# A change to a kernel

A Trainium2 kernel in raw Bass. Each change is traced through the code before it is run; then its result is given, and at the end why.

## The inputs

From the reference program:

~~~python
D_MODEL = 1024
BATCH = 1
SEQ = 512
DEPTH = 1
GRID_W = 64
CTX_LEN = 256
HG_HEADS = 4
HG_DK = 128
HG_DV = 128
HG_KEY = HG_HEADS * HG_DK
HG_VAL = HG_HEADS * HG_DV
HG_CHUNK = 64
ATT_HEADS = 8
ATT_KV_HEADS = 2
ATT_HEAD_DIM = 64
ATT_GROUPS = ATT_HEADS // ATT_KV_HEADS
ATT_Q = ATT_HEADS * ATT_HEAD_DIM
ATT_KV = ATT_KV_HEADS * ATT_HEAD_DIM
Q_BLOCK = 128
ROPE_AXIS_DIM = ATT_HEAD_DIM // 2
ROPE_THETA = 10000.0
N_EXPERTS = 16
EC_CAPACITY_FACTOR = 2
EXPERT_FF = 1024
IN_SPLITS = (HG_KEY, HG_KEY, HG_KEY, HG_VAL, HG_VAL, ATT_Q, ATT_KV, ATT_KV, D_MODEL, D_MODEL)
IN_COLS = 3 * HG_KEY + 2 * HG_VAL + ATT_Q + 2 * ATT_KV + 2 * D_MODEL
N_MOD = 6
NORM_EPS = 1e-6
HEAD_DIM = 64
N_ATTN_HEADS = 8
N_KV_GROUPS = 2
HEADS_PER_GROUP = N_ATTN_HEADS // N_KV_GROUPS
ATTN_WIDTH = N_ATTN_HEADS * HEAD_DIM
CONV_WIDTH = D_MODEL - ATTN_WIDTH
KV_WIDTH = N_KV_GROUPS * HEAD_DIM
N_BRANCH = 3
CMP_BLOCK = 32
CMP_STRIDE = 16
CMP_HIDDEN = 4 * HEAD_DIM
SEL_BLOCK = 64
WINDOW = 512
def setup_inputs(seed=0):
    out = dict(first_inputs(seed))
    for name, value in second_inputs(seed + 1).items():
        if name != "x":
            out[name + "_2"] = value
    return out
def setup_inputs(seed=0):
    import zlib
    import numpy as np
    out = dict(_drawn_inputs(seed))
    spreads = {}
    factors = {'ctx': 4.917,
     'b_mod': 3.23,
     'hg_norm_g': 3.653,
     'q_norm_g': 8.0,
     'k_norm_g': 8.0,
     'g_mix_norm_2': 3.026,
     'g_q_2': 8.0,
     'g_k_2': 8.0,
     'b_cmp1_2': 8.0,
     'b_cmp2_2': 30.916,
     'g_out_2': 4.507,
     'g_ffn_norm_2': 4.195}
    for name, (base, spread) in spreads.items():
        noise = np.random.default_rng([zlib.crc32(name.encode()), seed]).standard_normal(out[name].shape)
        drawn = base * np.exp(spread * noise) if base else spread * noise
        out[name] = __import__('jax').numpy.asarray(drawn.astype(out[name].dtype))
    for name, factor in factors.items():
        out[name] = (out[name] * factor).astype(out[name].dtype)
    return out
~~~

## The kernel

This version passes the check below. Parts that the changes do not touch are left out, as marked.

~~~python
from contextlib import ExitStack
import numpy as np
import concourse.bass as bass
from concourse import mybir
F32 = mybir.dt.float32
F32R = mybir.dt.float32r
U8 = mybir.dt.uint8
U32 = mybir.dt.uint32
ALU = mybir.AluOpType
ACT = mybir.ActivationFunctionType
AX = mybir.AxisListType.X
STAGE = 99
NS = 8
LEVELS = [64, 32, 16, 8, 4, 2, 1]
EPS = 1e-6
class Queue:
    def __init__(self, eng, sem, chain):
        self.eng, self.sem, self.chain, self.n, self.seen = eng, sem, chain, 0, {}
    def wait(self, *tokens):
        for t in tokens:
            if t is not None and self.seen.get(t[0].name, 0) < t[1]:
                self.seen[t[0].name] = t[1]
                self.eng.wait_ge(t[0], t[1])
    def __call__(self, fn, *tokens):
        self.wait(*tokens)
        if self.chain and self.n:
            self.wait((self.sem, self.n))
        fn(self.eng).then_inc(self.sem, 1)
        self.n += 1
        return (self.sem, self.n)
    @property
    def last(self):
        return (self.sem, self.n) if self.n else None
def program(nc, d, out):
    with ExitStack() as ctx:
        def sem(name):
            return ctx.enter_context(nc.semaphore(name))
        class Region:
            def __init__(self, tensor, lo, hi):
                self.tensor, self.at, self.hi = tensor, lo, hi
            def take(self, shape, dt):
                size = mybir.dt.size(dt)
                count = int(np.prod(shape[1:]))
                words = -(-count * size // 4)
                assert self.at + words <= self.hi, (shape, self.at, self.hi)
                a = self.tensor[0:shape[0], self.at:self.at + words]
                self.at += words
                if dt != F32:
                    a = a.bitcast(dt)
                if len(shape) > 2:
                    names = "abcdef"[:len(shape) - 1]
                    a = a.rearrange(f"p ({' '.join(names)}) -> p {' '.join(names)}", **dict(zip(names, shape[1:])))
                return a
        ND = 18552
        keep = ctx.enter_context(nc.sbuf_tensor("keep", [128, 9728], F32))
        KEEP, TOP = 4096, 9728
        def sb(name, shape, dt=F32, at=None):
            if at is None:
                return ctx.enter_context(nc.sbuf_tensor(name, shape, dt))
            if isinstance(at, ExitStack):
                return at.enter_context(nc.sbuf_tensor(name, shape, dt))
            return at.take(shape, dt)
        V = Queue(nc.vector, sem("s_v"), True)
        A = Queue(nc.scalar, sem("s_a"), True)
        G = Queue(nc.gpsimd, sem("s_g"), True)
        PE = Queue(nc.tensor, sem("s_pe"), False)
        SP = Queue(nc.sync, sem("s_sp"), False)
        PS = ctx.enter_context(nc.psum_tensor("PS", [128, 8 * 512], F32))
        released = [None] * 8
        class Banks:
            def __init__(self, lo, hi):
                self.lo, self.hi, self.at = lo, hi, lo
            def take(self, n=1):
                if self.at + n > self.hi:
                    self.at = self.lo
                b = self.at
                self.at = b + n if b + n < self.hi else self.lo
                for i in range(b, b + n):
                    assert released[i] != "held", "bank still held"
                    PE.wait(released[i])
                    released[i] = "held"
                return PS[:, b * 512:(b + n) * 512], (b, n)
            def free(self, key, tok):
                for i in range(key[0], key[0] + key[1]):
                    released[i] = tok
        banks = Banks(0, 8)
        def dma(q, dst, src, s, *tokens):
            q.wait(*tokens)
            q.eng.dma_start(dst, src).then_inc(s, 16)
            return (s, 16)
        ring = sb("ring", [128, NS, 2048])
        slot_sem = [sem(f"s_w{i}") for i in range(NS)]
        def cols(w, a, n):
            return (w[:, a:a + n].rearrange("(k p) n -> p k n", p=128), w.shape[0] // 128, n)
# ... lines 95 to 118 left out
        class Stream:
            def __init__(self):
                self.loaded, self.got, self.freed = 0, 0, 0
                self.pos, at = [], 0
                for _, k, n in units:
                    self.pos.append(at)
                    at += 1 if k * n <= 2048 and k == 4 else 2
                self.pos.append(at)
                self.count, self.need = [0] * NS, []
                for i in range(len(units)):
                    s = self.pos[i] % NS
                    self.count[s] += 16
                    self.need.append((slot_sem[s], self.count[s]))
            def load(self, tok=None):
                read = self.pos[self.freed]
                while self.loaded < len(units) and self.pos[self.loaded + 1] - NS <= read:
                    i = self.loaded
                    SP.wait(tok)
                    nc.sync.dma_start(self.view(i), units[i][0]).then_inc(self.need[i][0], 16)
                    self.loaded += 1
            def view(self, i):
                _, k, n = units[i]
                a = ring[:, :, :].rearrange("p s n -> p (s n)")
                o = self.pos[i] % NS * 2048
                return a[:, o:o + k * n].rearrange("p (k n) -> p k n", k=k)
            def get(self, *queues):
                i = self.got
                assert i < self.loaded
                for q in queues or (PE,):
                    q.wait(self.need[i])
                self.got += 1
                return self.view(i)
            def done(self, tok=None):
                self.freed = self.got
                self.load(tok or PE.last)
        W = Stream()
        ident = sb("ident", [128, 128])
        ones = sb("ones", [128, 128])
        rows = sb("rows", [128, 2, 128])
        colA = sb("colA", [128, 128])
        colB = sb("colB", [128, 64])
        gb = sb("gb", [128, 8, 64])
        masks = sb("masks", [128, 14, 128], U8)
        small = [sem(f"s_c{i}") for i in range(8)]
        s_rows, s_gb = sem("s_rows"), sem("s_gb")
        t_ones = V(lambda e: e.memset(ones[:, :], 1.0))
        t_rows0 = V(lambda e: e.memset(rows[:, :, :], 0.0))
        n = 0
        for t, name, k in ((0, "c", 8), (0, "c_ctx", 8), (0, "norm1_g", 8), (0, "norm2_g", 8), (0, "final_norm_g", 8),
# ... lines 168 to 176 left out
            n += 1
        t_rows = (s_rows, 16 * n)
        t_ident = dma(A, ident[:, :], d["k_ident"], small[0])
        ngb = 0
        for i, (name, o) in enumerate((("q_norm_g", 0), ("k_norm_g", 0), ("g_q_2", 0), ("g_k_2", 0), ("g_k_2", 64),
                                       ("g_k_2", 128), ("b_cmp2_2", 0), ("b_cmp2_2", 64))):
            nc.scalar.dma_start(gb[:, i, :], d[name][o:o + 64].partition_broadcast(128)).then_inc(s_gb, 16)
# ... lines 184 to 191 left out
        AB = sb("AB", [128, 3, 8])
        hT = sb("hT", [128, 8, 768], at=hctx)
        dyn = sb("dyn1", [128, ND], at=phase)
        base = Region(dyn, 0, ND)
        mstage = sb("mstage", [128, 14, 128], at=base)
        t_mst = dma(A, mstage, d["k_masks"], small[1])
        PE.wait(t_ident, t_rows)
        def transpose(dst, src, k=128):
            return nc.tensor.transpose(dst, src, ident[0:k, 0:k])
        bk, key = banks.take()
        transpose(bk[:, 0:128], rows[:, 0, :])
        tk = PE(lambda e: transpose(bk[:, 128:192], rows[0:64, 1, :], 64))
        V(lambda e: e.tensor_copy(colA[:, :], bk[:, 0:128]), tk)
        t_col = V(lambda e: e.tensor_copy(colB[:, :], bk[:, 128:192]))
        banks.free(key, t_col)
        t_masks = V(lambda e: e.tensor_copy(masks[:, :, :], mstage), t_mst)
        SP.wait(t_rows)
        W.load()
        cc = colA[:, 0:16].rearrange("p (s k) -> p s k", s=2)
        tk = A(lambda e: e.activation(sil[:, :, :], cc, ACT.Sigmoid), t_col)
        t_sil = V(lambda e: e.tensor_tensor(sil[:, :, :], sil[:, :, :], cc, ALU.mult), tk)
        bmod = colA[:, 64:112]
        V(lambda e: e.memset(mrow[:, :], 0.0))
        def mod_products(row, free=None):
            bk, key = banks.take()
            w = W.get()
# ... lines 218 to 228 left out
        def mod_columns(j0, state):
            row, t = state
            bt, kt_ = banks.take()
            PE.wait(t)
            for j in range(4):
                mod_columns.read = PE(lambda e: transpose(bt[:, 128 * j:128 * j + 128], row[:, 128 * j:128 * j + 128]))
            o = modc[:, j0:j0 + 4, :]
            t = V(lambda e: e.tensor_reduce(o, bt.rearrange("p (j c x) -> p j x c", j=4, c=4)[:, :, 0:2, :], AX, ALU.add),
                  mod_columns.read)
            banks.free(kt_, t)
            return V(lambda e: e.tensor_tensor(o, o, bmod[:, j0:j0 + 4].unsqueeze(2).broadcast_to([128, 4, 2]), ALU.add))
        def inv_root(dst, src, scale):
            t = V(lambda e: e.tensor_scalar(dst, src, scale, EPS, ALU.mult, ALU.add))
            t = A(lambda e: e.activation(dst, dst, ACT.Sqrt), t)
            return V(lambda e: e.reciprocal(dst, dst), t)
        sem_dbg = [0]
        xt = sb("xt", [128, 6, 1024], at=base)
        mrow2 = sb("mrow2", [128, 512], at=base)
        V(lambda e: e.memset(mrow2[:, :], 0.0))
        sqj = sb("sqj", [128, 1024], at=base)
        s_x = sem("s_x")
        nc.gpsimd.dma_start(xt[:, 0:2, :], d["ctx"].rearrange("(t p) n -> p t n", p=128)).then_inc(s_x, 16)
        nc.gpsimd.dma_start(xt[:, 2:6, :], d["x"].rearrange("(t p) n -> p t n", p=128)).then_inc(s_x, 16)
        for i in range(6):
            tk = A(lambda e, i=i: e.activation(sqj[:, :], xt[:, i, :], ACT.Square, accum_out=ss[:, i:i + 1]), (s_x, 32))
        V.wait(tk)
        inv_root(ss[:, 0:6], ss[:, 0:6], 1.0 / 1024)
        for i in range(6):
            t_xn = V(lambda e, i=i: e.tensor_scalar(xt[:, i, :], xt[:, i, :], ss[:, i:i + 1], None, ALU.mult))
        state, read = None, [None, None]
# ... lines 259 to 286 left out
        def proj(dst, pairs):
            m = len(pairs)
            for i, (l, r) in enumerate(pairs):
                f = lambda e, l=l, r=r, i=i: e.matmul(dst, l, r, start=(i == 0), stop=(i == m - 1))
                if i == m - 1:
                    return PE(f)
                f(nc.tensor)
# ... lines 294 to 296 left out
        oattT = sb("oattT", [128, 4, 512], at=slot2)
        oT = sb("oT", [128, 4, 512], at=slot2)
# ... lines 299 to 309 left out
        KK = sb("KK", [128, 2, 768], at=hg)
        GG = sb("GG", [128, 2, 768], at=hg)
        LF = sb("LF", [128, 2, 768], at=hg)
# ... lines 313 to 318 left out
        SS = sb("SS", [128, 4, 2, 128], at=hg)
# ... lines 320 to 362 left out
        def rotate(src, nt, nh, dst):
            s4 = src.rearrange("p t h (a u f) -> p t (h a) u f", a=2, u=2)
            sw = tA[:, 0:64 * nt * nh].rearrange("p (t h u f) -> p t h u f", t=nt, u=2, f=16)
            V(lambda e: e.tensor_copy(sw[:, :, :, 0, :], s4[:, :, :, 1, :]))
            V(lambda e: e.tensor_copy(sw[:, :, :, 1, :], s4[:, :, :, 0, :]))
            a4 = tA[:, 0:64 * nt * nh].rearrange("p (t h e) -> p t h e", h=nh, e=64)
            sn = rope[:, :, 1, :].unsqueeze(2).broadcast_to([128, nt, nh, 64])
            cs = rope[:, :, 0, :].unsqueeze(2).broadcast_to([128, nt, nh, 64])
            V(lambda e: e.tensor_tensor(a4, a4, sn, ALU.mult))
            V(lambda e: e.tensor_tensor(src, src, cs, ALU.mult))
            for i in range(nt):
                yield dst(i, src[:, i], a4[:, i])
# ... lines 375 to 580 left out
                    def views(l):
                        m = LEVELS[l]
                        v = lambda a: a.rearrange("p h (b u m) -> p h b u m", u=2, m=m)
                        return m, v(Xs[l % 2]), v(GG[:, :, 256:768]), v(KK[:, :, 256:768]), v(qh[:, :, :]), v(Ys[l % 2])
                    def exponents(l):
                        m, xv, gv, _, _, _ = views(l)
                        ref = gv[:, :, :, 0, m - 1:m] if r == 0 else gv[:, :, :, 1, 0:1]
                        ref = ref.broadcast_to([128, 2, 256 // m, m])
                        G(lambda e: e.tensor_tensor(xv[:, :, :, 0, :], ref, gv[:, :, :, 0, :], ALU.subtract),
                          t_mul[l - 2], t_gg)
                        t = G(lambda e: e.tensor_tensor(xv[:, :, :, 1, :], gv[:, :, :, 1, :], ref, ALU.subtract))
                        t_x[l] = A(lambda e: e.activation(Xs[l % 2], Xs[l % 2], ACT.Exp), t)
                    def select(l):
                        mk = masks[:, 7 * r + l, :].unsqueeze(1).broadcast_to([128, 4, 128])
                        for a in range(2):
                            bk, key, tk = got[l][a]
                            t = V(lambda e: e.copy_predicated(SS[:, 2 * a:2 * a + 2].rearrange("p c h t -> p (c h) t"),
                                                              mk, bk.rearrange("p (x t) -> p x t", x=4)), tk, t_masks)
                            banks.free(key, t)
                        return t
                    def scale(l):
                        _, xv, _, kv, qv, yv = views(l)
                        a, b = (kv, qv) if r == 0 else (qv, kv)
                        V.wait(t_x[l], t_y[l % 2])
                        V(lambda e: e.tensor_tensor(yv[:, :, :, 0, :], xv[:, :, :, 0, :], a[:, :, :, 0, :], ALU.mult))
                        t_mul[l] = V(lambda e: e.tensor_tensor(yv[:, :, :, 1, :], xv[:, :, :, 1, :], b[:, :, :, 1, :],
                                                               ALU.mult))
# ... lines 608 to 671 left out
        def put_q(i, a, b):
# ... lines 673 to 683 left out
            return t
        for n, t_qT in enumerate(rotate(q4, 4, 8, put_q)):
            if n == 1:
                next(two)
        t_pre = (V.last, A.last, PE.last)
        banks.hi, banks.at = 6, 0
        one = attention1()
        more = [one, two]
        while more:
            for g_ in list(more):
                if g_ in more and next(g_, "end") == "end":
                    more = [x for x in more if x is not g_]
        t_oatt = t_o = (V.sem, V.n)
        t_hg_pe = PE.last
        t_hg_a = A.last
        banks.hi = 8
        def handover():
            last = (V.last, A.last, G.last, PE.last)
            for q in (V, A, G):
                q.wait(*last)
        def split(dst, src, *tokens, hi=None):
            t = (hi or A)(lambda e: e.copy(dst[0], src) if (hi or A) is A else e.tensor_copy(dst[0], src), *tokens)
            return V(lambda e: e.tensor_tensor(dst[1], src, dst[0].bitcast(F32), ALU.subtract), t)
        def split_scaled(dst, src, col, *tokens):
            t = A(lambda e: e.activation(dst[0], src, ACT.Copy, scale=col), *tokens)
            return V(lambda e: e.scalar_tensor_tensor(dst[1], src, col, dst[0].bitcast(F32), ALU.mult, ALU.subtract), t)
        class Parts:
            def __init__(self, tensor):
                self.t, self.n, self.free = tensor, 0, [None, None]
            def put(self, src):
                a, b = src.shape[1], src.shape[2]
                i = self.n % 2
                self.n += 1
                out = [self.t[:, i, x, 0:a * b].rearrange("p (a b) -> p a b", b=b) for x in range(2)]
                tok = split(out, src, self.free[i])
                return out, tok, i
        def run(parts, items):
            ahead = []
            for n in range(len(items) + 1):
                if n < len(items):
                    get, free, use = items[n]
                    out, tok, i = parts.put(get())
                    if free:
                        W.done(tok)
                    ahead.append((out, tok, i, use))
                if n:
                    out, tok, i, use = ahead.pop(0)
                    PE.wait(tok)
                    use(out)
                    parts.free[i] = PE.last
        def products(dst, w, x, ks, first=True, last=True, ready=None):
            m = len(ks)
            for n, k in enumerate(ks):
                if ready:
                    PE.wait(ready[k])
                for j, (a, b) in enumerate(((0, 0), (0, 1), (1, 0))):
                    f = lambda e: e.matmul(dst, w(a, k), x(b, k), start=(first and n == 0 and j == 0),
                                           stop=(last and n == m - 1 and j == 2))
                    tk = PE(f) if n == m - 1 and j == 2 else f(nc.tensor)
            return tk
        def column_items(slab_cols, nk, xR, evac, ready=None):
            items = []
            state = {}
            total = sum(slab_cols)
            n = 0
            for ncol in slab_cols:
                for j in range(ncol):
                    def get(j=j):
                        if j == 0:
                            state["w"] = W.get(A)
                        return state["w"][:, :, 128 * j:128 * j + 128]
                    def use(out, n=n):
                        bk, key = banks.take()
                        tk = products(bk, lambda a, k: out[a][:, k, :], lambda b, k: xR[b][:, k, :], range(nk),
                                      ready=ready)
                        evac(n, bk, key, tk)
                    items.append((get, j == ncol - 1, use))
                    n += 1
            return items
        t_mod = V.last
        phase.close()
        handover()
        phase = ExitStack()
        hR = sb("hR1", [128, 2, 8, 512], F32R, at=phase)
        wR = sb("wR1", [128, 2, 2, 1024], F32R, at=phase)
        aR = sb("aR1", [128, 2, 4, 512], F32R, at=phase)
        small2 = sb("small2", [128, 2048], at=phase)
        r2 = Region(small2, 0, 2048)
        sg = sb("sg", [128, 2, 512], at=r2)
        rn = sb("rn", [128, 512], at=r2)
        tm = sb("tm", [128, 512], at=r2)
        parts = Parts(wR)
        h2 = (hR[:, 0], hR[:, 1])
        a2 = (aR[:, 0], aR[:, 1])
        PE.wait(t_o, t_hg_a)
        t_hR = [split((hR[:, 0, k], hR[:, 1, k]), hT[:, k, 256:768]) for k in range(8)]
        wr = hT[:, 0, 512:640].rearrange("p (k n) -> p k n", k=8)
        iot = hT[:, 1:3, 512:768]
        s_wr, s_iot = sem("s_wr"), sem("s_iot")
        def out_gate(h, bk, key, tk):
            s = h % 2
            t = A(lambda e: e.activation(sg[:, s, :], bk, ACT.Sigmoid), tk, t_og.get(h - 2))
            t = V(lambda e: e.tensor_tensor(sg[:, s, :], sg[:, s, :], bk, ALU.mult), t)
            banks.free(key, t)
            t = V(lambda e: e.tensor_tensor(tm[:, :], sg[:, s, :], oT[:, h, :], ALU.mult), t_og.get(h - 1))
            t_og[h] = split((aR[:, 0, h], aR[:, 1, h]), tm[:, :], t)
        t_og, t_so = {}, [None, None]
        for h in range(4):
            t = A(lambda e: e.activation(sg[:, h % 2, :], oT[:, h, :], ACT.Square), t_so[h % 2])
            bk, key = banks.take()
            t_so[h % 2] = tk = PE(lambda e: e.matmul(bk, ones[:, :], sg[:, h % 2, :], start=True, stop=True), t)
            rh = (rn, tm)[h % 2]
            t = V(lambda e: e.tensor_scalar(rh[:, :], bk, 1.0 / 128, EPS, ALU.mult, ALU.add), tk)
            banks.free(key, t)
            t = A(lambda e: e.activation(rh[:, :], rh[:, :], ACT.Sqrt), t)
            V(lambda e: e.reciprocal(rh[:, :], rh[:, :]), t)
            t_on = V(lambda e: e.scalar_tensor_tensor(oT[:, h, :], rh[:, :], colA[:, 112 + h:113 + h], oT[:, h, :],
                                                      ALU.mult, ALU.mult))
        A.wait(t_on)
        run(parts, column_items([4], 8, h2, out_gate, t_hR))
        A.wait(t_hR[-1])
        nc.scalar.dma_start(wr, d["w_router"].rearrange("(k p) n -> p k n", p=128)).then_inc(s_wr, 16)
        nc.scalar.dma_start(iot, d["k_iota"].rearrange("(a b) -> a b", a=2).partition_broadcast(128)).then_inc(s_iot, 16)
        uT = hT[:, :, 0:512]
        t_sg = {}
        def branch(br):
            items, state = [], {}
            for dt_ in range(8):
                def get_b(dt_=dt_):
                    return state["b"][:, :, 128 * dt_:128 * dt_ + 128]
                def get_g(dt_=dt_):
                    if dt_ == 0:
                        state["b"] = W.get(A)
                    if dt_ % 4 == 0:
                        state["g"] = W.get(A)
                    return state["g"][:, :, 128 * (dt_ % 4):128 * (dt_ % 4) + 128]
                def use_g(out, dt_=dt_):
                    bk, key = banks.take()
                    tk = products(bk, lambda a, k: out[a][:, k, :], lambda b, k: hR[:, b, k, :], range(8))
                    t_sg[dt_] = A(lambda e: e.activation(sg[:, dt_ % 2, :], bk, ACT.Sigmoid), tk, t_sg.get(("u", dt_ - 2)))
                    banks.free(key, t_sg[dt_])
                def use_b(out, dt_=dt_):
                    bk, key = banks.take()
                    if dt_ == 0:
                        PE.wait(t_a2[br])
                    if br and dt_ == 7:
                        for k in range(7):
                            t_uR.append(split((hR[:, 0, k], hR[:, 1, k]), uT[:, k, :], V.last, PE.last))
                    tk = products(bk, lambda a, k: out[a][:, k, :], lambda b, k: aR[:, b, k, :], range(4))
                    s = dt_ % 2
                    if br == 0:
                        t = V(lambda e: e.tensor_tensor(uT[:, dt_, :], sg[:, s, :], bk, ALU.mult), tk, t_sg[dt_])
                        banks.free(key, t)
                    else:
                        t = V(lambda e: e.tensor_tensor(sg[:, s, :], sg[:, s, :], bk, ALU.mult), tk, t_sg[dt_])
                        banks.free(key, t)
                        t = V(lambda e: e.tensor_tensor(uT[:, dt_, :], uT[:, dt_, :], sg[:, s, :], ALU.add))
                        if 2 <= dt_ < 6:
                            turn_x(2 * dt_ - 4)
                            turn_x(2 * dt_ - 3)
                    t_sg[("u", dt_)] = t
                items += [(get_g, False, use_g), (get_b, dt_ == 7, use_b)]
            return items
        t_a2, t_uR, t_xs = [t_og[3]], [], {}
        top = Region(keep, KEEP, TOP)
        xT = sb("xT", [128, 8, 512], at=top)
        def turn_x(k):
            b1, k1 = banks.take()
            PE.wait((s_x2, 16))
            for i in range(4):
                mm = lambda e, i=i: transpose(b1[:, 128 * i:128 * i + 128], xk[:, i, 128 * k:128 * k + 128])
                tk = PE(mm) if i == 3 else mm(nc.tensor)
            t_xs[k] = A(lambda e: e.copy(xT[:, k, :], b1), tk)
            banks.free(k1, t_xs[k])
        for br in range(2):
            if br == 1:
                for k in range(4):
                    t = split((aR[:, 0, k], aR[:, 1, k]), oattT[:, k, :], PE.last)
                t_a2.append(t)
                xk = sb("xk", [128, 4, 1024], at=Region(keep, 0, KEEP))
                s_x2 = sem("s_x2")
                A.wait(t, t_o)
                nc.scalar.dma_start(xk[:, :, :], d["x"].rearrange("(t p) n -> p t n", p=128)).then_inc(s_x2, 16)
            t_sg.clear()
            run(parts, branch(br))
        t_uR.append(split((hR[:, 0, 7], hR[:, 1, 7]), uT[:, 7, :], V.last))
        t_xT = t_xs[7]
        V.wait(t_mod, t_xT)
        sq = sb("sq", [128, 2, 512], at=top)
        rinv = sb("rinv", [128, 512], at=top)
        class Squares:
            def __init__(self, nk, mats, pool):
                self.nk, self.mats = nk, mats
                self.banks = [pool.take() for _ in mats(0)]
                self.pending, self.rel = None, {}
            def add(self, k, src, tok):
                t = A(lambda e: e.activation(sq[:, k % 2, :], src, ACT.Square), tok, self.rel.get(k % 2))
                self.flush()
                self.pending = (k, t)
            def flush(self):
                if self.pending:
                    k, t = self.pending
                    for (bk, key), m in zip(self.banks, self.mats(k)):
                        self.rel[k % 2] = self.tok = PE(
                            lambda e: e.matmul(bk, m, sq[:, k % 2, :], start=(k == 0), stop=(k == self.nk - 1)), t)
                    self.pending = None
        def one_mat(k):
            return [ones[:, :]]
        def root(dst, total):
            total.flush()
            bk, key = total.banks[0]
            t = V(lambda e: e.tensor_scalar(dst, bk, 1.0 / 1024, EPS, ALU.mult, ALU.add), total.tok)
            banks.free(key, t)
            t = A(lambda e: e.activation(dst, dst, ACT.Sqrt), t)
            return V(lambda e: e.reciprocal(dst, dst), t)
        banks.hi, banks.at = 6, 0
        total = Squares(8, one_mat, Banks(6, 7))
        def add_y(n, bk, key, tk):
            t = V(lambda e: e.scalar_tensor_tensor(xT[:, n, :], bk, modc[:, 16 + n, 0:1], xT[:, n, :],
                                                   ALU.mult, ALU.add), tk)
            banks.free(key, t)
            total.add(n, xT[:, n, :], t)
        run(parts, column_items([4, 4], 8, h2, add_y, t_uR))
        t_x1 = V.last
        root(rinv[:, :], total)
        banks.hi = 8
        phase.close()
        handover()
        phase = ExitStack()
        dyn = sb("dyn2", [128, ND], at=phase)
        def column_norm(srcT, nk, sq, rinv, tok):
            bk, key = banks.take()
            rel = [None, None]
            for k in range(nk):
                t = A(lambda e: e.activation(sq[:, k % 2, :], srcT[:, k, :], ACT.Square), tok, rel[k % 2])
                f = lambda e: e.matmul(bk, ones[:, :], sq[:, k % 2, :], start=(k == 0), stop=(k == nk - 1))
                rel[k % 2] = PE(f, t)
            t = V(lambda e: e.tensor_scalar(rinv, bk, 1.0 / (128 * nk), EPS, ALU.mult, ALU.add), PE.last)
            banks.free(key, t)
            t = A(lambda e: e.activation(rinv, rinv, ACT.Sqrt), t)
            return V(lambda e: e.reciprocal(rinv, rinv), t)
        if STAGE <= 4:
            return finish(nc, ctx, V, A, SP, sem)
        moe, moe2 = Region(dyn, 0, ND), Region(keep, 0, KEEP)
        h2T = hT[:, 0:8, 0:512]
        xeT = sb("xeT", [128, 8, 2, 128], at=moe)
        h2k = sb("h2k", [128, 4, 1024], at=moe2)
        xe = sb("xe", [128, 1024], at=moe)
        ye = sb("ye", [128, 2, 1024], at=moe)
        PT = sb("PT", [128, 2, 512], at=moe)
# ... lines 934 to 944 left out
        idx = sb("idx", [128, 8], U32, at=moe)
        s_h2, s_gi, s_ga = sem("s_h2"), sem("s_gi"), sem("s_ga")
        V(lambda e: e.scalar_tensor_tensor(AB[:, 0, :], modc[:, 32:40, 0], 1.0, colA[:, 24:32], ALU.add, ALU.mult))
        t_h2 = []
        for k in range(8):
            t = V(lambda e: e.scalar_tensor_tensor(h2T[:, k, :], xT[:, k, :], AB[:, 0, k:k + 1], rinv[:, :],
                                                   ALU.mult, ALU.mult))
            t_h2.append(A(lambda e: e.activation(h2T[:, k, :], h2T[:, k, :], ACT.Identity, bias=modc[:, 24 + k, 0:1]), t))
        bk, key = banks.take()
        PE.wait((s_wr, 16))
# ... lines 955 to 960 left out
        bk, key = banks.take()
# ... lines 962 to 968 left out
        h2d = nc.dram_tensor("h2_scratch", (512, 1024), F32, kind="Internal").ap()
# ... lines 970 to 988 left out
        bk, key = banks.take()
# ... lines 990 to 1005 left out
        bk, key = banks.take()
        PE.wait((s_gi, 64))
        transpose(bk[:, 0:8], gi8[:, 0, :], 8)
        tk = PE(lambda e: transpose(bk[:, 8:16], gi8[:, 1, :], 8))
# ... lines 1010 to 1012 left out
        def gather(p, tok):
            G.wait(t_idx, (s_h2, 16), tok)
            nc.gpsimd.indirect_dma_start(xe[:, :], None, h2d, bass.IndirectOffsetOnAxis(ap=idx[:, p:p + 1], axis=0))\
                .then_inc(s_ga, 16)
            return (s_ga, 16 * (p + 1))
        def expert_in(p, ta):
            for q in range(2):
                bk, key = banks.take()
                PE.wait(ta)
                for k in range(4):
                    mm = lambda e, k=k: transpose(bk[:, 128 * k:128 * k + 128],
                                                  xe[:, 512 * q + 128 * k:512 * q + 128 * k + 128])
                    tk = PE(mm) if k == 3 else mm(nc.tensor)
                t = A(lambda e: e.copy(xeT[:, 4 * q:4 * q + 4, p % 2, :], bk.rearrange("p (k s) -> p k s", k=4)), tk)
                banks.free(key, t)
            return tk, t
# ... lines 1029 to 1047 left out
        def scatter(p, after=None):
            for k in range(8):
                bk, key = banks.take()
                tk = PE(lambda e: e.matmul(bk, ye[:, p % 2, 128 * k:128 * k + 128], PT[:, p % 2, :], start=True, stop=True),
                        t_sc[("ye", p)])
                t = V(lambda e: e.scalar_tensor_tensor(xT[:, k, :], bk, modc[:, 40 + k, 0:1], xT[:, k, :],
                                                       ALU.mult, ALU.add), tk)
                banks.free(key, t)
                if after:
                    after(k, t)
            t_sc[p] = tk
# ... lines 1059 to 1098 left out
        banks.hi, banks.at = 6, 0
# ... lines 1100 to 1121 left out
        hR = sb("hR2", [128, 2, 8, 512], F32R, at=rctx)
        wR = sb("wR2", [128, 2, 2, 1024], F32R, at=rctx)
        tmp = sb("tmp2", [128, 2, 512], at=rctx)
        parts = Parts(wR)
        h2 = (hR[:, 0], hR[:, 1])
# ... lines 1127 to 1131 left out
        mixT = sb("mixT", [128, 8, 512], at=Region(keep, 0, KEEP))
# ... lines 1133 to 1141 left out
        vc = sb("vc", [128, 4, 512], at=cv)
        def token_items(n_cols, c0, evac, first=True):
            items, state = [], {}
            step = 2 if n_cols > 256 else 2
            for kk in range(0, 8, step):
                def get(kk=kk):
                    if first and kk == 0:
                        token_items.w = W.get(A)
                    return token_items.w[:, kk:kk + step, c0:c0 + n_cols]
                def use(out, kk=kk):
                    if kk == 0:
                        state["b"] = [banks.take() for _ in range(4)]
                    for i in range(4):
                        bk, key = state["b"][i]
                        for k in range(step):
                            for j, (a, b) in enumerate(((0, 0), (0, 1), (1, 0))):
                                f = lambda e: e.matmul(bk[:, 0:n_cols], hR[:, a, kk + k, 128 * i:128 * i + 128],
                                                       out[b][:, k, :], start=(kk + k + j == 0),
                                                       stop=(kk + k == 7 and j == 2))
                                tk = PE(f) if k == step - 1 and j == 2 else f(nc.tensor)
                        if kk + step == 8:
                            evac(i, bk, key, tk)
                items.append((get, kk + step == 8, use))
            return items
        def raw_items():
            items = []
            for v in range(2):
                def get(v=v):
                    if v == 0:
                        token_items.w = W.get(A)
                    return token_items.w[:, :, 128 * v:128 * v + 128]
                def use(out, v=v):
                    bk, key = banks.take()
                    tk = products(bk, lambda a, k: out[a][:, k, :], lambda b, k: hR[:, b, k, :], range(8),
                                  ready=t_h3)
                    banks.free(key, A(lambda e: e.copy(kcv[:, v, :], bk), tk))
                items.append((get, False, use))
            return items
        def to_ksw(i, bk, key, tk):
            banks.free(key, A(lambda e: e.copy(ksw[:, i, :], bk[:, 0:256]), tk))
        def to_q2(i, bk, key, tk):
            banks.free(key, A(lambda e: e.copy(q2[:, i, :], bk), tk))
        def to_kww(i, bk, key, tk):
            A(lambda e: e.copy(kww[:, i, :], bk[:, 0:256]), tk)
            banks.free(key, A(lambda e: e.activation(gat[:, i, :], bk[:, 256:280], ACT.Sigmoid)))
        def to_h(c, bk, key, tk):
            banks.free(key, A(lambda e: e.copy(uh[:, c % 4, 2:514], bk), tk))
        def conv(c, bk, key, tk):
            V(lambda e: e.tensor_tensor(uh[:, c, 2:514], uh[:, c, 2:514], bk, ALU.mult), tk, t_uh[c])
            banks.free(key, V.last)
            for tap in range(3):
                w1 = colB[:, 16 + 4 * tap + c:17 + 4 * tap + c]
                if tap == 0:
                    V(lambda e: e.tensor_scalar(vc[:, c, :], uh[:, c, 0:512], w1, None, ALU.mult))
                else:
                    V(lambda e: e.scalar_tensor_tensor(vc[:, c, :], uh[:, c, tap:tap + 512], w1, vc[:, c, :],
                                                       ALU.mult, ALU.add))
        t_uh = {}
        def conv_items(c, bk, key, tk):
            if c < 4:
                t_uh[c] = A(lambda e: e.copy(uh[:, c, 2:514], bk), tk)
                banks.free(key, t_uh[c])
            elif c < 8:
                conv(c - 4, bk, key, tk)
            else:
                banks.free(key, V(lambda e: e.tensor_tensor(vc[:, c - 8, :], vc[:, c - 8, :], bk, ALU.mult), tk))
# ... lines 1208 to 1261 left out
        bk, key = banks.take()
# ... lines 1263 to 1271 left out
        bk, key = banks.take()
# ... lines 1273 to 1330 left out
        bk, key = banks.take()
        tk = PE(lambda e: transpose(bk[:, 0:32], kcm[:, 0, :], 32), t)
# ... lines 1333 to 1409 left out
        def turn2(n):
            i, h = its[n]
            s, nk = n % 4, 128 * (i + 1)
            PE.wait(e_done[n])
            for v in range(2):
                bk, key = banks.take()
                for c in range(i + 1):
                    mm = lambda e: transpose(bk[:, 128 * c:128 * c + 128], p2[:, s, v, 128 * c:128 * c + 128])
                    tk = PE(mm) if c == i else mm(nc.tensor)
                t_pT[n] = A(lambda e: e.copy(p2T[:, n % 2, v, 0:nk], bk[:, 0:nk]), tk, rel_pT.get(n - 2))
                banks.free(key, t_pT[n])
            rel_p[n] = tk
        def values2(n, t_o2):
# ... lines 1423 to 1431 left out
            r2 = st2[:, n % 6, 2, :]
            V(lambda e: e.reciprocal(r2, st2[:, n % 6, 1, :]), e_done[n])
            V(lambda e: e.tensor_tensor(r2, r2, gat[:, i, 3 * h + 1:3 * h + 3], ALU.mult))
            oh = o2[:, i % 2, 64 * h:64 * h + 64]
# ... lines 1436 to 1439 left out
            if h == 7:
# ... lines 1441 to 1449 left out
                for k in range(4):
                    mm = lambda e: transpose(bt[:, 128 * k:128 * k + 128], o2n[:, 128 * k:128 * k + 128])
                    rel_on = PE(mm) if k == 3 else mm(nc.tensor)
                t = V(lambda e: e.tensor_tensor(mixT[:, 0:4, 128 * i:128 * i + 128],
                                                bt.rearrange("p (k q) -> p k q", k=4),
                                                colA[:, 48:52].unsqueeze(2).broadcast_to([128, 4, 128]), ALU.mult), rel_on)
                banks.free(kt_, t)
            return t
        t_o2 = {}
        for n in range(36):
            if n < 32:
                scores2(n)
            if n % 8 == 2 and n < 32:
                i = its[n - 2][0]
                t_o2[i] = cmp_part(i)
# ... lines 1465 to 1469 left out
        if STAGE <= 6:
            return finish(nc, ctx, V, A, SP, sem)
        phase.close()
        hctx.close()
        handover()
        phase = ExitStack()
        hR = sb("hR3", [128, 2, 8, 512], F32R, at=phase)
        wR = sb("wR3", [128, 2, 2, 1024], F32R, at=phase)
        xR = sb("xR3", [128, 2, 8, 512], F32R, at=phase)
        tmp = sb("tmp3", [128, 4, 512], at=phase)
        parts = Parts(wR)
        h2 = (hR[:, 0], hR[:, 1])
        t_mR = [split((hR[:, 0, k], hR[:, 1, k]), mixT[:, k, :]) for k in range(8)]
        banks.hi, banks.at = 7, 0
        total = Squares(8, one_mat, Banks(7, 8))
        def add_o(n, bk, key, tk):
            t = V(lambda e: e.tensor_tensor(xT[:, n, :], xT[:, n, :], bk, ALU.add), tk)
            banks.free(key, t)
            total.add(n, xT[:, n, :], t)
            t_h4.append(split_scaled((xR[:, 0, n], xR[:, 1, n]), xT[:, n, :], colA[:, 56 + n:57 + n], t))
        t_h4 = []
        run(parts, column_items([4, 4], 8, h2, add_o, t_mR))
        t_x4 = V.last
        root(rinv[:, :], total)
        banks.hi = 8
        xo = mixT[:, :, :].rearrange("p (i q) n -> p i q n", q=2)
        for i in range(4):
            for q in range(2):
                bk, key = banks.take()
                PE.wait(t_x4)
                for k in range(4):
# ... lines 1501 to 1504 left out
        rel_u = [PE.last, PE.last]
        uR = hR[:, :, :, :].rearrange("p x (s k) t -> p s x k t", s=2)
        h4 = (xR[:, 0], xR[:, 1])
        t_u = {}
        def up_items(r):
            def evac(j, bk, key, tk):
                m = tmp[:, j % 4, :]
                t = V(lambda e: e.scalar_tensor_tensor(m, bk, 0.0, rinv[:, :], ALU.max, ALU.mult), tk,
                      t_u.get(("tmp", j % 4)))
                banks.free(key, t)
                t = G(lambda e: e.tensor_tensor(m, m, m, ALU.mult), t)
                t_u[r] = t_u[("tmp", j % 4)] = split((uR[:, r % 2, 0, j], uR[:, r % 2, 1, j]), m, t, rel_u[r % 2])
            return column_items([4], 8, h4, evac, t_h4 if r == 0 else None)
        def down_items(r):
            items, state = [], {}
            for k in range(4):
                def get(k=k):
                    if k == 0:
                        state["w"] = W.get(A)
                    return state["w"][:, k:k + 1, :]
                def use(out, k=k):
                    if k == 0:
                        PE.wait(t_u[r])
                        state["b"] = [banks.take() for _ in range(8)]
                    for b in range(8):
                        i, q = b // 2, b % 2
                        bk, key = state["b"][b]
                        for n, (x, y) in enumerate(((0, 0), (0, 1), (1, 0))):
                            f = lambda e: e.matmul(bk, uR[:, r % 2, x, k, 128 * i:128 * i + 128],
                                                   out[y][:, 0, 512 * q:512 * q + 512],
                                                   start=(k == 0 and n == 0), stop=(k == 3 and n == 2))
                            tk = PE(f) if n == 2 else f(nc.tensor)
                        if k == 3:
                            rel_u[r % 2] = tk
                            state["t"] = V(lambda e: e.tensor_tensor(xo[:, i, q, :], xo[:, i, q, :], bk, ALU.add),
                                           tk, t_xo)
                            banks.free(key, state["t"])
                items.append((get, k == 3, use))
            return items
        items = up_items(0)
# ... lines 1545 to 1548 left out
        s_out = sem("s_out")
        SP.wait(t)
        nc.sync.dma_start(out.rearrange("(i p) n -> p i n", p=128),
                          mixT[:, :, :].rearrange("p (i q) n -> p i (q n)", q=2)).then_inc(s_out, 16)
        SP.wait((s_out, 16))
        phase.close()
def finish(nc, ctx, V, A, SP, sem):
    pass
def constants():
# ... lines 1558 to 1585 left out
_FLAT = ["c", "c_ctx", "b_mod", "norm1_g", "norm2_g", "hg_lb_logits", "hg_norm_g", "q_norm_g", "k_norm_g",
         "final_norm_g", "g_mix_norm_2", "g_q_2", "g_k_2", "pe_cmp_2", "b_cmp1_2", "b_cmp2_2", "conv_w_2", "g_out_2",
         "g_ffn_norm_2"]
_FIRST = ["x", "ctx", "w_mod", "w_in", "w_branch_a", "w_branch_b", "w_out", "w_router", "w_exp_gate", "w_exp_up",
          "w_exp_down", "w_in_2", "w_cmp1_2", "w_cmp2_2", "w_o_2", "w_up_2", "w_down_2"]
def kernel(**inputs):
# ... lines 1592 to 1602 left out
    for name, a in arrays.items():
        sent[f"in_{name}_dram"] = a
        d[name] = nc.dram_tensor(f"in_{name}_dram", a.shape, mybir.dt.from_np(a.dtype), kind="ExternalInput").ap()
    out = nc.dram_tensor("out_0_dram", (512, 1024), F32, kind="ExternalOutput").ap()
# ... lines 1607 to 1610 left out
~~~

## The check

Each version is built for the chip and then run in the instruction-level simulator with its race detector on. The run must end, and the outputs must be finite and agree with the reference within bounds. A version can fail by a data race, a semaphore race, a deadlock, NaN or inf, wrong values, a read of memory that it has not written, or a refusal by the build. The simulator fills memory that was never written with NaN and refuses most reads of bytes that still belong to an earlier tile.

## Change 1, to the kernel above

~~~diff
--- before.py
+++ after.py
@@ -205,7 +205,6 @@
         t_col = V(lambda e: e.tensor_copy(colB[:, :], bk[:, 128:192]))
         banks.free(key, t_col)
         t_masks = V(lambda e: e.tensor_copy(masks[:, :, :], mstage), t_mst)
-        SP.wait(t_rows)
         W.load()
         cc = colA[:, 0:16].rearrange("p (s k) -> p s k", s=2)
         tk = A(lambda e: e.activation(sil[:, :, :], cc, ACT.Sigmoid), t_col)
@@ -717,7 +716,7 @@
                 out = [self.t[:, i, x, 0:a * b].rearrange("p (a b) -> p a b", b=b) for x in range(2)]
                 tok = split(out, src, self.free[i])
                 return out, tok, i
-        def run(parts, items):
+        def run(parts, items, start=None):
             ahead = []
             for n in range(len(items) + 1):
                 if n < len(items):
@@ -726,6 +725,8 @@
                     if free:
                         W.done(tok)
                     ahead.append((out, tok, i, use))
+                    if n == 0 and start:
+                        start()
                 if n:
                     out, tok, i, use = ahead.pop(0)
                     PE.wait(tok)
@@ -772,11 +773,11 @@
         sg = sb("sg", [128, 2, 512], at=r2)
         rn = sb("rn", [128, 512], at=r2)
         tm = sb("tm", [128, 512], at=r2)
+        sq1 = sb("sq1", [128, 2, 512], at=Region(keep, KEEP + 4096, TOP))
         parts = Parts(wR)
         h2 = (hR[:, 0], hR[:, 1])
         a2 = (aR[:, 0], aR[:, 1])
         PE.wait(t_o, t_hg_a)
-        t_hR = [split((hR[:, 0, k], hR[:, 1, k]), hT[:, k, 256:768]) for k in range(8)]
         wr = hT[:, 0, 512:640].rearrange("p (k n) -> p k n", k=8)
         iot = hT[:, 1:3, 512:768]
         s_wr, s_iot = sem("s_wr"), sem("s_iot")
@@ -787,20 +788,32 @@
             banks.free(key, t)
             t = V(lambda e: e.tensor_tensor(tm[:, :], sg[:, s, :], oT[:, h, :], ALU.mult), t_og.get(h - 1))
             t_og[h] = split((aR[:, 0, h], aR[:, 1, h]), tm[:, :], t)
-        t_og, t_so = {}, [None, None]
-        for h in range(4):
-            t = A(lambda e: e.activation(sg[:, h % 2, :], oT[:, h, :], ACT.Square), t_so[h % 2])
+        t_og, t_so, t_sq, t_hR = {}, {}, {}, []
+        def head_squares(h):
+            t_sq[h] = A(lambda e: e.activation(sq1[:, h % 2, :], oT[:, h, :], ACT.Square), t_so.get(h - 2))
+        def first_splits():
+            head_squares(0)
+            head_squares(1)
+            t_hR.extend(split((hR[:, 0, k], hR[:, 1, k]), hT[:, k, 256:768]) for k in range(8))
+        def head_norm1(h):
             bk, key = banks.take()
-            t_so[h % 2] = tk = PE(lambda e: e.matmul(bk, ones[:, :], sg[:, h % 2, :], start=True, stop=True), t)
-            rh = (rn, tm)[h % 2]
-            t = V(lambda e: e.tensor_scalar(rh[:, :], bk, 1.0 / 128, EPS, ALU.mult, ALU.add), tk)
+            t_so[h] = tk = PE(lambda e: e.matmul(bk, ones[:, :], sq1[:, h % 2, :], start=True, stop=True), t_sq[h])
+            t = V(lambda e: e.tensor_scalar(rn[:, :], bk, 1.0 / 128, EPS, ALU.mult, ALU.add), tk)
             banks.free(key, t)
-            t = A(lambda e: e.activation(rh[:, :], rh[:, :], ACT.Sqrt), t)
-            V(lambda e: e.reciprocal(rh[:, :], rh[:, :]), t)
-            t_on = V(lambda e: e.scalar_tensor_tensor(oT[:, h, :], rh[:, :], colA[:, 112 + h:113 + h], oT[:, h, :],
-                                                      ALU.mult, ALU.mult))
-        A.wait(t_on)
-        run(parts, column_items([4], 8, h2, out_gate, t_hR))
+            t = A(lambda e: e.activation(rn[:, :], rn[:, :], ACT.Sqrt), t)
+            if h < 2:
+                head_squares(h + 2)
+            V(lambda e: e.reciprocal(rn[:, :], rn[:, :]), t)
+            V(lambda e: e.scalar_tensor_tensor(oT[:, h, :], rn[:, :], colA[:, 112 + h:113 + h], oT[:, h, :],
+                                               ALU.mult, ALU.mult))
+        def with_norm(h, item):
+            get, free, use = item
+            def both(out):
+                head_norm1(h)
+                use(out)
+            return get, free, both
+        gates = column_items([4], 8, h2, out_gate, t_hR)
+        run(parts, [with_norm(h, item) for h, item in enumerate(gates)], first_splits)
         A.wait(t_hR[-1])
         nc.scalar.dma_start(wr, d["w_router"].rearrange("(k p) n -> p k n", p=128)).then_inc(s_wr, 16)
         nc.scalar.dma_start(iot, d["k_iota"].rearrange("(a b) -> a b", a=2).partition_broadcast(128)).then_inc(s_iot, 16)
@@ -820,7 +833,8 @@
                 def use_g(out, dt_=dt_):
                     bk, key = banks.take()
                     tk = products(bk, lambda a, k: out[a][:, k, :], lambda b, k: hR[:, b, k, :], range(8))
-                    t_sg[dt_] = A(lambda e: e.activation(sg[:, dt_ % 2, :], bk, ACT.Sigmoid), tk, t_sg.get(("u", dt_ - 2)))
+                    t_sg[dt_] = A(lambda e: e.activation(sg[:, dt_ % 2, :], bk, ACT.Sigmoid), tk,
+                                  t_sg.get(("u", 8 * br + dt_ - 2)))
                     banks.free(key, t_sg[dt_])
                 def use_b(out, dt_=dt_):
                     bk, key = banks.take()
@@ -841,7 +855,11 @@
                         if 2 <= dt_ < 6:
                             turn_x(2 * dt_ - 4)
                             turn_x(2 * dt_ - 3)
-                    t_sg[("u", dt_)] = t
+                    t_sg[("u", 8 * br + dt_)] = t
+                    if dt_ == 7 and br == 0:
+                        turn_to_attention()
+                    if dt_ == 7 and br == 1:
+                        t_uR.append(split((hR[:, 0, 7], hR[:, 1, 7]), uT[:, 7, :], t))
                 items += [(get_g, False, use_g), (get_b, dt_ == 7, use_b)]
             return items
         t_a2, t_uR, t_xs = [t_og[3]], [], {}
@@ -855,20 +873,14 @@
                 tk = PE(mm) if i == 3 else mm(nc.tensor)
             t_xs[k] = A(lambda e: e.copy(xT[:, k, :], b1), tk)
             banks.free(k1, t_xs[k])
-        for br in range(2):
-            if br == 1:
-                for k in range(4):
-                    t = split((aR[:, 0, k], aR[:, 1, k]), oattT[:, k, :], PE.last)
-                t_a2.append(t)
-                xk = sb("xk", [128, 4, 1024], at=Region(keep, 0, KEEP))
-                s_x2 = sem("s_x2")
-                A.wait(t, t_o)
-                nc.scalar.dma_start(xk[:, :, :], d["x"].rearrange("(t p) n -> p t n", p=128)).then_inc(s_x2, 16)
-            t_sg.clear()
-            run(parts, branch(br))
-        t_uR.append(split((hR[:, 0, 7], hR[:, 1, 7]), uT[:, 7, :], V.last))
-        t_xT = t_xs[7]
-        V.wait(t_mod, t_xT)
+        xk = sb("xk", [128, 4, 1024], at=Region(keep, 0, KEEP))
+        s_x2 = sem("s_x2")
+        def turn_to_attention():
+            for k in range(4):
+                t = split((aR[:, 0, k], aR[:, 1, k]), oattT[:, k, :], PE.last)
+            t_a2.append(t)
+            A.wait(t)
+            nc.scalar.dma_start(xk[:, :, :], d["x"].rearrange("(t p) n -> p t n", p=128)).then_inc(s_x2, 16)
         sq = sb("sq", [128, 2, 512], at=top)
         rinv = sb("rinv", [128, 512], at=top)
         class Squares:
@@ -900,10 +912,10 @@
         total = Squares(8, one_mat, Banks(6, 7))
         def add_y(n, bk, key, tk):
             t = V(lambda e: e.scalar_tensor_tensor(xT[:, n, :], bk, modc[:, 16 + n, 0:1], xT[:, n, :],
-                                                   ALU.mult, ALU.add), tk)
+                                                   ALU.mult, ALU.add), tk, t_xs[n])
             banks.free(key, t)
             total.add(n, xT[:, n, :], t)
-        run(parts, column_items([4, 4], 8, h2, add_y, t_uR))
+        run(parts, branch(0) + branch(1) + column_items([4, 4], 8, h2, add_y, t_uR))
         t_x1 = V.last
         root(rinv[:, :], total)
         banks.hi = 8
@@ -1479,7 +1491,7 @@
         tmp = sb("tmp3", [128, 4, 512], at=phase)
         parts = Parts(wR)
         h2 = (hR[:, 0], hR[:, 1])
-        t_mR = [split((hR[:, 0, k], hR[:, 1, k]), mixT[:, k, :]) for k in range(8)]
+        t_mR = []
         banks.hi, banks.at = 7, 0
         total = Squares(8, one_mat, Banks(7, 8))
         def add_o(n, bk, key, tk):
@@ -1488,7 +1500,8 @@
             total.add(n, xT[:, n, :], t)
             t_h4.append(split_scaled((xR[:, 0, n], xR[:, 1, n]), xT[:, n, :], colA[:, 56 + n:57 + n], t))
         t_h4 = []
-        run(parts, column_items([4, 4], 8, h2, add_o, t_mR))
+        run(parts, column_items([4, 4], 8, h2, add_o, t_mR), lambda: t_mR.extend(
+            split((hR[:, 0, k], hR[:, 1, k]), mixT[:, k, :]) for k in (4, 5, 6, 7, 0, 1, 2, 3)))
         t_x4 = V.last
         root(rinv[:, :], total)
         banks.hi = 8
~~~

### Trace

1. The hunks, in order.
- `SP.wait(t_rows)` before the first `W.load()` is dropped; it touches the SP queue, the ring and `slot_sem`.
- `run` gains `start`, called after the first put.
- `sq1` is placed in `keep` at words 8192 to 9216. The splits of `hT` move into `first_splits`, and the per-head norm moves into the gate items through `head_norm1`, with `rn`, `sq1`, `t_so` and `t_sq`.
- The `t_sg` keys become `8 * br + dt_`. `turn_to_attention` and the eighth `t_uR` split move into `use_b`.
- `xk` and `s_x2` are created earlier. The wait on `t_mod, t_xT` goes, and `add_y` waits on `t_xs[n]`.
- Both branches and the w_out columns share one `run`, after `banks.hi = 6` and after bank 6 is taken.
- `t_mR` becomes an empty list, filled by `start` in the order (4, 5, 6, 7, 0, 1, 2, 3).

2. Dropped SP wait. Does a ring load need the rows? The ring loads write only `ring`, and each increments `need[i][0]`, its own slot semaphore. Readers wait in `W.get`. PE still has `PE.wait(t_ident, t_rows)`. Nothing printed needs the SP wait for data; it only held back traffic.

3. `sq1` placement. `top` starts at 4096, and `xT` takes 4096 words up to 8192. `sq` then takes 8192 to 9216, so `sq1` is exactly the later `sq`. `oattT` and `oT` lie in `slot2`, whose line is left out. Earlier V, A, G and PE work on the area is closed by `handover()`. The first `sq` write on A comes after A has waited for later PE tokens (the `tk` of `out_gate` and of the branches), and matmuls complete in program order. That closes `sq` against `sq1`.

4. Head norms, by hand. `first_splits` issues squares 0 and 1, then the eight splits. At the use of item 0, `head_norm1(0)` waits `t_sq[0]`, PE reads `sq1[:, 0]`, and V writes `rn`. A takes the root, then square 2 into slot 0 with `t_so.get(0)`. V then computes the reciprocal and scales `oT[:, 0]`.
Square h finishes before Sqrt h on A's chained queue, and V waits for Sqrt h, so scaling `oT[:, h]` cannot overtake the square. Heads 2 and 3 issue no further square. `rn` is reused only in V's chained order. The gate's `oT[:, h, :]` read follows the scaling on V.

5. `ready` for the gates. `t_hR` is empty when `column_items` is called, but the same list object is tested inside `products`, after `start` has extended it. Its order is 0 to 7, so `ready[k]` is the split of k. Closed.

6. The `sg` guard across the branches. At br 1, dt 0 the key is ("u", 6), the last V reader of slot 0; dt 1 takes ("u", 7). At br 0, dt 0 the lookup gives None. A's copy in the gate's `split(..., tm, t)` has already waited for the V product that follows every gate read of `sg`. Closed.

7. Boundary of branches 0 and 1. Items 0 to 15 are branch 0. At n = 15 the put frees the ring with its split token. At n = 16 the put gets two units and writes part 0, guarded by `parts.free[0]` after item 14. Then item 15 is used: products on `aR`, the V multiply, and `turn_to_attention`.
Its splits wait on `PE.last`, which is the last matmul that read `aR`. Item 17 waits `t_a2[1]`, appended by then. The ring loads depend only on split tokens, not on item 15's matmuls, so no cycle appears.

8. `xk` load. `A.wait(t)` waits for the last V split. V is chained, so every earlier V read of `oT` and `oattT` is complete, and `t_o` is an older V value. PE waits `(s_x2, 16)` in `turn_x`. Closed.

9. Boundary to w_out. `use_b` at dt 7 of branch 1 splits k = 0 to 6 after `V.last, PE.last`, and item 30 was the last reader of the old `hR`. The eighth split waits `t`, the add into `uT[:, 7]`. The list order is 0 to 7, complete before item 32 is used. `add_y` waits `t_xs[n]`, and `modc` was written by V itself before, with the chain between. Six rotating banks are enough, since each use releases what it takes; bank 6 is held only by `total`. Closed.

10. Last hunk. The list is filled in the order of the generator:
`split((hR[:, 0, k], hR[:, 1, k]), mixT[:, k, :]) for k in (4, 5, 6, 7, 0, 1, 2, 3)`.
Let V's count before these splits be c; each split adds one V instruction. Then `t_mR[0]` = c+1 is the split of k = 4, `t_mR[3]` = c+4 is k = 7, `t_mR[4]` = c+5 is k = 0, and `t_mR[7]` = c+8 is k = 3. Does the consumer index by position or by k? `products` says `for n, k in enumerate(ks)` with `ks = range(8)` and `PE.wait(ready[k])`, then it reads `x(b, k)`, here `xR[b][:, k, :]`, that is `hR[:, b, k]`.

11. First trip. Item 0, k = 0: PE waits V >= c+1 and runs three matmuls reading `hR[:, 0, 0]` and `hR[:, 1, 0]`. These are written by the fifth A copy and by V instruction c+5. For k = 1 it waits c+2, and the writer is c+6; k = 2 waits c+3 against c+7; k = 3 waits c+4 against c+8. For k = 4 it waits c+5 while c+1 suffices. So four k blocks are read four splits early.

12. Does another PE wait cover it? `PE.wait(tok)` takes item 0's part split, issued before `start`, hence at most c. `banks.take` waits on bank releases older than this phase's splits, and so does the `Squares` bank. The put of item 1 is issued on A and V before item 0 is used, but its token is awaited only at item 1. Nothing orders the k = 0 to 3 matmuls of item 0 after their writers. Splits run serially through A and V, each over 512 columns, so four of them outlast three matmuls. The read really comes first, not merely possibly.

13. What is met first? The PE read of `hR3` blocks 0 to 3 is unordered with the A copies and V subtractions that write them, on every schedule. The bytes are in a freshly placed tensor, so stale data or NaN could also surface, but the direct fault is a read and a write of one SBUF area that no semaphore orders.

14. Weighing. The long merge of the branches holds in the printed lines. The permuted fill of `t_mR` against indexing by k does not, and the race detector should report it as a data race. An unwritten or stale read is the second candidate, wrong values the third.

Verdict before the run: it fails with a data race (chance of passing: 3 in 100).

### Result

The version read memory that it had not written, or went out of bounds.

~~~text
RuntimeError: Attempt to read data for sbuf tensor hR3 (id: 33) accessed memory that's potentially conflicting with
  - hT (line 61, 
~~~

## Trying a fix

Steps 10 to 13 found it: `ready[k]` for k = 0 to 3 returns the tokens of k = 4 to 7. The message, cut after `hT (line 61,`, names `hR3`, whose unwritten blocks still hold bytes of the closed `hT`. Each token must be stored under its own k.

~~~diff
--- before.py
+++ after.py
@@ -1492,5 +1492,5 @@
         parts = Parts(wR)
         h2 = (hR[:, 0], hR[:, 1])
-        t_mR = []
+        t_mR = {}
         banks.hi, banks.at = 7, 0
         total = Squares(8, one_mat, Banks(7, 8))
@@ -1501,6 +1501,6 @@
             t_h4.append(split_scaled((xR[:, 0, n], xR[:, 1, n]), xT[:, n, :], colA[:, 56 + n:57 + n], t))
         t_h4 = []
-        run(parts, column_items([4, 4], 8, h2, add_o, t_mR), lambda: t_mR.extend(
-            split((hR[:, 0, k], hR[:, 1, k]), mixT[:, k, :]) for k in (4, 5, 6, 7, 0, 1, 2, 3)))
+        run(parts, column_items([4, 4], 8, h2, add_o, t_mR), lambda: t_mR.update(
+            (k, split((hR[:, 0, k], hR[:, 1, k]), mixT[:, k, :])) for k in (4, 5, 6, 7, 0, 1, 2, 3)))
         t_x4 = V.last
         root(rinv[:, :], total)
~~~

With c the V count before the splits, `ready[0]` now waits for c+5, the split that writes block 0, and `ready[3]` for c+8. Waiting for V also covers the A copies, because each V split waits for its copy. The issue order stays 4 to 7 first, and `products` tests the same dictionary after it is filled. No tile, bank or semaphore changes. The remaining risk is a fault elsewhere in the merged branches that this read hid. Chance of passing: 93 in 100.

The patched version passed the check.

The run confirms that keeping each token under its own k removes the refused read; on a chip the patched version was not run. The patch cures the fault and keeps the later, reordered splits. With the order that the change chose, `ready[0]` is c+5, so PE's first product follows the splits of blocks 4 to 7. Taking `ks` in the issue order would be another place to mend. The other hunks passed together, so none is proven alone.

## Why change 1 failed

The rule comes from `products`: before PE reads block k it must have waited for the V split that wrote block k, or for a later V count. The wait may be the one on `ready[k]` or an earlier one; blocks 4 to 7 were covered by later counts, blocks 0 to 3 by none. Before the change the list was filled for k in `range(8)`, so position and block agreed and each wait covered its writer. The check refuses most reads of bytes that still belong to an earlier tile.

A chip would be harmed: the Trainium skill's architecture page says engines synchronize only through semaphores, and nothing ordered these matmuls after their writers, so PE could multiply old bytes.

The trace in hindsight. Steps 10 to 12 found the cause, and their arithmetic recounts correctly. Step 13 chose the wrong class: "the direct fault is a read and a write of one SBUF area that no semaphore orders". It assumed that the race report comes before the memory check. Step 12 had already concluded that the read comes before the writers, and the printed `hctx.close()` followed by `sb("hR3", ...)` shows a new tensor with no earlier contents of its own. The stated check refuses most reads of bytes that still belong to an earlier tile, so a read that comes first will mostly meet that refusal, as this one did. Step 13 mentioned stale data and step 14 ranked it second, without weighing it against step 12.

Step 7's "`PE.last`, which is the last matmul that read `aR`" holds, since item 15's products come just before. Step 12's claim that four splits outlast three matmuls was given no timing, but the message bears out an early read.

To carry over. When the order in which a token list is filled changes, check whether its consumer indexes by position or by block. If the early read is the first use of a newly placed tensor, expect the refusal of unwritten or old bytes ahead of a race report.
